# A change to a kernel

A Trainium2 kernel in raw Bass. Each change is traced through the code before it is run; then its result is given, and at the end why.

## The inputs

From the reference program:

~~~python
D_MODEL = 1024
BATCH = 1
SEQ = 512
DEPTH = 2
GRID_W = 64
CTX_LEN = 256
N_MIXERS = 2
RMS_EPS = 1e-6
RW_HEAD = 64
RW_WIDTH = D_MODEL
RW_HEADS = RW_WIDTH // RW_HEAD
W_LORA = 64
A_LORA = 64
RW_IN_COLS = 4 * RW_WIDTH + 2 * (W_LORA + A_LORA)
RW_MIX_COLS = 3 * RW_WIDTH + 2 * (W_LORA + A_LORA)
GN_EPS = 64e-5
DA_HEADS = 8
DA_HEAD = 64
DA_VHEAD = 2 * DA_HEAD
DA_QW = DA_HEADS * 2 * DA_HEAD
DA_VW = DA_HEADS * DA_VHEAD
DA_GW = DA_VW
DA_IN_COLS = 2 * DA_QW + DA_VW + DA_GW
SUBLN_EPS = 1e-5
ROPE_THETA = 10000.0
ROPE_FREQS = DA_HEAD // 4
Q_BLOCK = 128
N_A = (DEPTH + 1) // 2
N_B = DEPTH // 2
EPS = 1e-6
N_MOD = 9
GROUP_W = 256
MIX_W = 4 * GROUP_W
FNET_HEADS = 4
FNET_HD = GROUP_W // FNET_HEADS
MLA_HEADS = 4
QK_NOPE = 64
QK_ROPE = 32
AXIS_ROPE = QK_ROPE // 2
V_HD = 64
Q_RANK = 192
KV_RANK = 128
ROPE_BASE = 10000.0
SGU_HEADS = 4
SGU_HD = GROUP_W // SGU_HEADS
SGU_CHUNK = 128
POOL_WINDOWS = (2, 4, 8, 16)
POOL_GROUPS = len(POOL_WINDOWS)
D_FF = 2816
OFF_F = 0
def setup_inputs(seed=0):
    out = dict(first_inputs(seed))
    for name, value in second_inputs(seed + 1).items():
        if name != "x":
            out[name + "_2"] = value
    return out
def setup_inputs(seed=0):
    import zlib
    import numpy as np
    out = dict(_drawn_inputs(seed))
    spreads = {}
    factors = {'norm_g': 6.042,
     'rw_w2': 44.588,
     'rw_a0': 7.036,
     'rw_a2': 7.198,
     'rw_gn_g': 64.0,
     'rw_gn_b': 64.0,
     'da_qn': 42.377,
     'da_kn': 49.826,
     'da_lam': 8.0,
     'da_subln': 177.336,
     'ctx_2': 64.0,
     'c_ctx_2': 20.191,
     'g_ffn1_2': 21.368,
     'g_q_2': 200.0,
     'w_uq_2': 10.314,
     'g_kv_2': 200.0,
     'g_sgu_2': 29.208,
     'b_sgu_2': 200.0,
     's_pool_2': 22.52,
     'g_ffn2_2': 22.216,
     'rw_kk': 6.877,
     'b_ada_2': 8.0,
     'w13_ffn1_2': 4.157,
     'w2_ffn1_2': 4.194,
     'g_mix_2': 6.58,
     'w_in_2': 2.972,
     'w_fnet_2': 23.799,
     'w_ukv_2': 3.398,
     'w_sgu_2': 8.0,
     'w_pool_2': 8.0,
     'w_out_2': 2.939,
     'w13_ffn2_2': 4.161,
     'w2_ffn2_2': 4.17}
    for name, (base, spread) in spreads.items():
        noise = np.random.default_rng([zlib.crc32(name.encode()), seed]).standard_normal(out[name].shape)
        drawn = base * np.exp(spread * noise) if base else spread * noise
        out[name] = jnp.asarray(drawn.astype(out[name].dtype))
    for name, factor in factors.items():
        out[name] = (out[name] * factor).astype(out[name].dtype)
    return out
~~~

## The kernel

This version passes the check below. Parts that the changes do not touch are left out, as marked.

~~~python
import math
from contextlib import ExitStack
import concourse.bass as bass
import numpy as np
from concourse import mybir
from concourse.alu_op_type import AluOpType as ALU
F32 = mybir.dt.float32
F32R = mybir.dt.float32r
ACT = mybir.ActivationFunctionType
AX = mybir.AxisListType.X
P = 128
D = 1024
# ... lines 13 to 15 left out
T = LAT + CTX
NB = T // P
CH = 64
NCH = T // CH
HD = 64
# ... lines 21 to 23 left out
FT = D_FF // P
DEPTH = 2
# ... lines 26 to 29 left out
PSUM_BANK = 512
LATC = LAT // CH
ORDER = (
# ... lines 33 to 35 left out
def constant_tables():
    t = {}
    row, col = np.arange(P)[:, None], np.arange(P)[None, :]
# ... lines 39 to 41 left out
    def rotation(n, half, start=0):
# ... lines 43 to 53 left out
def wkv_tables():
    t = {}
    row, col = np.arange(P)[:, None] % CH, np.arange(CH)[None, :]
# ... lines 57 to 93 left out
        both = np.stack([np.cos(a) * s, -np.sin(a) * s], 0).reshape(2, L // P, P, L)
# ... lines 95 to 104 left out
    out, at = {}, 0
# ... lines 106 to 214 left out
        self.name, self.base, self.per = name, 1, 1
    def at(self, i, k):
        return self.per * i + (self.base + k)
# ... lines 218 to 220 left out
    def mark(self, ins, sig=None):
        sig = sig or self.own
# ... lines 223 to 225 left out
    def __call__(self, ins, sig=None):
        sig = self.mark(ins, sig)
        self.eng.wait_ge(sig.h, sig.at(self.i, self.count[sig]))
    def end(self, before={}):
        for sig, n in self.count.items():
            n -= before.get(sig, 0)
            assert n == sig.per, f"{sig.name}: {n} a turn, stated {sig.per}"
class RowNorm:
    def __init__(self, K, C, at, buf, sum_banks, pair=False):
        self.K, self.C, self.at, self.buf, self.sum_banks, self.pair = K, C, at, [b[:, 0:C] for b in buf], sum_banks, pair
        self.parts = BOTH if C == T else ((0, C // 2), (C // 2, C // 2))
        self.adds = KT - 3 if pair else KT - 2
        sig = K.sig
# ... lines 239 to 241 left out
        self.std, self.rec = K.small[:, 0:C // P], K.small[:, 8:8 + C // P]
    def tiles(self, p):
        c0, n = self.parts[p]
        return range(c0 // P, (c0 + n) // P)
    def square(self, act, k):
        if k > 2 and (k < KT - 1 or not self.pair):
            act.wait_ge(self.acc_ready.h, self.acc_ready.at(0, k - 2))
        self.K.nc.scalar.activation(self.buf[k and 1 + k % 2], self.K.x3(self.K.X)[:, k, 0:self.C], ACT.Square).then_inc(self.sq_ready.h, 1)
    def square_last(self, act, p):
# ... lines 251 to 253 left out
        self.K.nc.scalar.activation(self.buf[2][:, c0:c0 + n], self.K.x3(self.K.X)[:, KT - 1, c0:c0 + n], ACT.Square).then_inc(self.sq_ready.h, 1)
    def root_table(self, act):
        self.K.nc.scalar.activation(self.K.small[:, 500:501], self.K.const("eps")[:, 0:1], ACT.Sqrt)
    def add(self, dve, L, k):
        dve.wait_ge(self.sq_ready.h, self.sq_ready.at(0, k + 1))
        L(self.K.nc.vector.tensor_tensor(self.buf[0], self.buf[0], self.buf[1 + k % 2], ALU.add), self.acc_ready)
    def add_first(self, pool):
        for k in range(1, KT - 2):
# ... lines 262 to 264 left out
            self.K.nc.gpsimd.tensor_tensor(self.buf[0], self.buf[0], self.buf[1 + k % 2], ALU.add).then_inc(self.acc_ready.h, 1)
    def add_last(self, dve, p):
# ... lines 267 to 271 left out
        self.K.nc.vector.tensor_tensor(dst, dst, self.buf[1 if self.pair else 2][:, c0:c0 + n], ALU.add).then_inc(self.last_ready.h, 1)
    def root(self, act, p):
        act.wait_ge(self.sum_done.h, self.sum_done.at(0, p + 1))
        t = self.tiles(p)
        at = self.sum_at(p) + t[0]
        self.K.nc.scalar.activation(self.std[:, t[0]:t[-1] + 1], self.K.PS[:, at:at + len(t)], ACT.Sqrt, bias=self.K.const("eps")[:, 0:1],
                                    scale=1.0 / D).then_inc(self.std_ready.h, 1)
    def reciprocal(self, dve, L, p):
        dve.wait_ge(self.std_ready.h, self.std_ready.at(0, p + 1))
        t = self.tiles(p)
        L.mark(self.K.nc.vector.reciprocal(self.rec[:, t[0]:t[-1] + 1], self.std[:, t[0]:t[-1] + 1]), self.rec_ready)
    def sum_at(self, p):
        return 512 * self.sum_banks[p]
    def spread(self, pe, free, n):
        pe.wait_ge(*free)
        self.K.keep_awake(self.sum_banks[0], n)
        mm, PS, ones = self.K.nc.tensor.matmul, self.K.PS, self.K.const("ones")[:, 0:1]
        pe.wait_ge(self.acc_ready.h, self.acc_ready.at(0, self.adds))
        if self.pair:
            for p in range(2):
                for t in self.tiles(p):
                    mm(PS[:, self.sum_at(p) + t:self.sum_at(p) + t + 1], self.buf[0][:, t * P:t * P + P], ones, start=t == self.tiles(p)[0],
                       stop=False, skip_group_check=True)
        for p in range(2):
            pe.wait_ge(self.last_ready.h, self.last_ready.at(0, p + 1))
            src = self.buf[2 if self.pair else 0]
            for t in self.tiles(p):
                ins = mm(PS[:, self.sum_at(p) + t:self.sum_at(p) + t + 1], src[:, t * P:t * P + P], ones, start=not self.pair, stop=True,
                         skip_group_check=self.pair)
            ins.then_inc(self.sum_done.h, 1)
# ... lines 302 to 308 stand in the diff
        self.K.advance(self.adds, self.acc_ready)
        self.K.advance(2, self.last_ready, self.sum_done, self.std_ready, self.rec_ready)
        self.K.advance(1, self.rstd_done)
class Kernel:
    def __init__(self, nc, stack, dram):
# ... lines 314 to 325 left out
        self.PS = stack.enter_context(nc.psum_tensor("banks", [P, 8 * PSUM_BANK], F32))
        self.landing, = self.place("all", [("landing", 4096, F32, 44672)])
        self.land = [self.landing[:, 2048 * s:2048 * s + 2048] for s in range(2)]
    def sb(self, scope, name, n, dt=F32):
        return scope.enter_context(self.nc.sbuf_tensor(name, [P, n], dt))
# ... lines 331 to 350 left out
    def prefetch(self, sp, n, src):
        sp.dma_start(self.land[n], src).then_inc(self.sig(f"w_ready{n}", 16).h, 16)
    def keep_awake(self, b, n):
        for _ in range(n):
            self.nc.tensor.matmul(self.PS[:, b * 512:b * 512 + 256], self.const("ident"), self.consts[:, 0:256], start=True, stop=True)
    def sig(self, name, per=1):
        s = self.signals[name]
        s.per = per
        return s
# ... lines 360 to 362 left out
    def const(self, name):
        if name in self.wkv_at:
            at, n = self.wkv_at[name]
            return self.wkv_consts[:, at:at + n]
        at, n = self.const_at[name]
        return self.consts[:, at:at + n]
    def par(self, name):
        at, n = PARAM_AT[name]
# ... lines 371 to 374 left out
        out, at = [], 0
# ... lines 376 to 380 left out
    def opening(self):
        nc, PS = self.nc, self.PS
        X, HN = self.x3(self.X), self.x3(self.HN)
# ... lines 384 to 387 left out
        two = lambda k: slice(2 * k, 2 * k + 2)
# ... lines 389 to 396 left out
        std, rec = self.small[:, 0:8], self.small[:, 8:16]
# ... lines 398 to 401 left out
        ident, ones, eps = self.const("ident"), self.const("ones"), self.const("eps")[:, 0:1]
        bank = lambda b, n=512: PS[:, b * 512:b * 512 + n]
        row_bank, rstd_bank = bank(6, P), 4
        turn_bank = lambda s: bank((3, 7)[s % 2], P)
        mm, tt = nc.tensor.matmul, nc.vector.tensor_tensor
        sig = self.sig
# ... lines 408 to 446 left out
        with nc.Block() as block:
            @block.sync
            def _(sp):
# ... lines 450 to 452 left out
                for ready, col in zip(pair_w, (1, 0, 2, 3)):
                    sp.dma_start(W_pair[:, :, col * P:col * P + P], self.dram["rw_pair"][0][:, :, col * P:col * P + P]).then_inc(ready.h, 16)
# ... lines 455 to 457 left out
            def _(pe):
# ... lines 459 to 468 left out
                def tile_turn(s):
# ... lines 470 to 472 left out
                    nc.tensor.transpose(turn_bank(s), rows[:, s % 2], ident).then_inc(turned.h, 1)
# ... lines 474 to 477 left out
                pe.wait_ge(acc_ready.h, acc_ready.at(0, KT - 1))
                for b in range(NB):
                    ins = mm(bank(rstd_bank)[:, b:b + 1], HN[:, 0, b * P:b * P + P], ones[:, 0:1], start=True, stop=True)
                ins.then_inc(sum_done.h, 1)
# ... lines 482 to 488 stand in the diff
                    tile_turn(s)
                self.keep_awake(0, 2)
                pe.wait_ge(added.h, added.at(TILES - 2, 1))
                for k in range(KT):
# ... lines 493 to 504 left out
            def _(act):
# ... lines 506 to 520 left out
                nc.scalar.activation(std[:, 0:NB], bank(rstd_bank, NB), ACT.Sqrt, bias=eps, scale=1.0 / D).then_inc(std_ready.h, 1)
# ... lines 522 to 559 left out
            def _(dve):
# ... lines 561 to 575 left out
                def hat(k):
                    tt(HN[:, k], X[:, k], bank(rstd_bank, T), ALU.mult).then_inc(hat_ready.h, 1)
# ... lines 578 to 629 left out
    def linear(self, name, x, segs, gate, C_norm, norm_at, also):
        nc, PS, X = self.nc, self.PS, self.x3(self.X)
        C, G = segs[-1][0] + segs[-1][1], 4
# ... lines 633 to 638 left out
        src = self.dram[name]
        norm_buf = [self.arena[:, 20480 + T * n:20480 + T * n + T] for n in range(3)]
        norm = RowNorm(self, C_norm, norm_at, norm_buf, (0, 1))
        sig, mm = self.sig, nc.tensor.matmul
# ... lines 643 to 645 left out
        bank = lambda m, c0, n: PS[:, 2 * (m % 4) * 512 + c0:2 * (m % 4) * 512 + c0 + n]
        halves = lambda k: slice(2 * k, 2 * k + 2)
        with nc.Block() as block:
            @block.sync
            def _(sp):
                for dst, from_, ready in also["first"]:
                    sp.dma_start(dst, from_).then_inc(ready.h, 16)
                for g in range(2, G):
                    sp.wait_ge(w_lo.h, w_lo.at(0, 2 + g))
                    sp.dma_start(land[g], src[g]).then_inc(w_ready[g % 2].h, 16)
# ... lines 656 to 764 left out
    def ffn(self, layer, which, segs, m, gain, tag, following):
        nc, PS, X = self.nc, self.PS, self.x3(self.X)
        C = segs[-1][0] + segs[-1][1]
# ... lines 768 to 835 left out
        half = self.small[:, 32:48].rearrange("p (k c) -> p k c", c=2)
        tt, stt, mm = nc.vector.tensor_tensor, nc.vector.scalar_tensor_tensor, nc.tensor.matmul
        bank = lambda b, n=H: PS[:, b * 512:b * 512 + n]
        spans = [(0, C)] if C <= 512 else [(0, H), (H, H)]
        sig = self.sig
# ... lines 841 to 846 left out
        sil_ready, g_ready, ghi, glo = sig("silu_a_ready0"), sig("g_full_ready0"), sig("g_hi_ready0"), sig("g_lo_ready")
# ... lines 848 to 865 left out
        with nc.Block() as block:
            @block.sync
            def _(sp):
                for n, (kind, u, j) in list(enumerate(loads))[2:]:
                    sp.wait_ge(wlo.h, wlo.at(0, last_slot[n - 2] + 1))
                    if kind == "g":
                        src = self.dram[f"w13_{which}"][layer, u // (FT // 2), u % (FT // 2)].rearrange("p k n -> p (k n)")
                    else:
                        src = self.dram[f"w2_{which}"][layer, 2 * u + j]
                    sp.dma_start(land[n % 2], src).then_inc(w_ready[n % 2].h, 16)
# ... lines 876 to 974 left out
            def _(act):
# ... lines 976 to 985 left out
                def gate_half(u, h, src):
                    if u >= 2:
                        act.wait_ge(glo.h, glo.at(0, u - 1))
                    nc.scalar.activation(SG[u % 2][:, h * H:h * H + H], src, ACT.Silu).then_inc(sil_ready.h, 1)
                def g_high(u):
                    act.wait_ge(g_ready.h, g_ready.at(0, 2 * u + 2))
# ... lines 992 to 1004 left out
                def after(n):
# ... lines 1006 to 1019 left out
                    elif strassen and part == P6:
                        done()
                        act.wait_ge(g_ready.h, g_ready.at(0, 2 * u - 1))
# ... lines 1023 to 1025 left out
                    elif strassen and part == P7:
                        done()
                        act.wait_ge(g_ready.h, g_ready.at(0, 2 * u))
# ... lines 1029 to 1068 left out
            def _(dve):
# ... lines 1070 to 1085 left out
                def gated(u, h, value):
                    g = SG[u % 2][:, h * H:h * H + H]
                    dve.wait_ge(sil_ready.h, sil_ready.at(0, 2 * u + h + 1))
                    tt(g, g, value, ALU.mult).then_inc(g_ready.h, 1)
# ... lines 1090 to 1153 left out
                stt(A, scale, 1.0, gain.unsqueeze(2).broadcast_to([P, KT, 2]), ALU.add, ALU.mult).then_inc(gain_ready.h, 1)
# ... lines 1155 to 1201 left out
    def final(self, gain):
        nc, PS, X = self.nc, self.PS, self.x3(self.X)
# ... lines 1204 to 1206 left out
        with nc.Block() as block:
            @block.vector
            def _(dve):
                for k in range(KT):
                    nc.vector.scalar_tensor_tensor(out[:, k], X[:, k, 0:LAT], gain[:, k:k + 1], PS[:, 6 * 512:7 * 512], ALU.mult, ALU.mult).then_inc(made.h, 1)
# ... lines 1212 to 1226 left out
        some, more, lo, h0, h1, wlo = self.overlay("rwkv", [
            ("rw_x_hi", 6 * T, y), ("rw_x_hi2", 2 * T, land), ("rw_x_lo", KT * T, 0), ("rw_w_hi0", KT * P, land + 2 * T),
            ("rw_w_hi1", KT * P, land + 2 * T + KT * P), ("rw_w_lo", 4096, KT * T)])
# ... lines 1230 to 1234 left out
    def rwkv(self):
        nc, PS = self.nc, self.PS
        blk, ident = self.const("head_ones"), self.const("ident")
# ... lines 1238 to 1240 left out
        two = lambda ap: ap.rearrange("p (d n) -> p d n", d=2)
# ... lines 1242 to 1249 left out
        KR = a[6].rearrange("p (w d n) -> p w d n", w=2, n=T)
        Kt, Rt, kb, bb = KR[:, 0], KR[:, 1], two(a[7]), two(a[8])
# ... lines 1252 to 1261 left out
        with_own, without = (E2[:, 0, :, 1:65], E2[:, 1, :, 0:64]), (E2[:, 0, :, 0:64], E2[:, 1, :, 1:65])
# ... lines 1263 to 1266 left out
        MK = [t.rearrange("p (b h d w n) -> p b h d w n", b=3, h=2, d=2, w=2) for t in (MK0, MK1)]
        XR = [t.rearrange("p (b d w h n) -> p b d w h n", b=3, d=2, w=2, h=2) for t in (XR0, XR1)]
        As = [t.rearrange("p (h b d n) -> p h b d n", h=2, b=3, d=2) for t in (As0, As1)]
        GK = [t.rearrange("p (b d h x n) -> p b d h x n", b=3, d=2, h=2, x=2) for t in (GK0, GK1)]
        kbb = [t.rearrange("p (b x h n) -> p b x h n", b=3, x=4, h=2) for t in (ZT0, ZT1)]
        Zs = [t[:, 0:768].rearrange("p (c b d n) -> p c b d n", c=2, b=3, d=2) for t in (ZT0, ZT1)]
        Ts = [t[:, 768:1536].rearrange("p (b d c n) -> p b d c n", b=3, d=2, c=2) for t in (ZT0, ZT1)]
        Vt = [t.rearrange("p (b h n) -> p b h n", b=3, h=2) for t in (Vt0, Vt1)]
        EPc = [self.small[:, 400 + 24 * s:424 + 24 * s].rearrange("p (c b d) -> p c b d", c=2, d=2) for s in range(2)]
        kstd, krec, ostd, orec = (self.small[:, 448 + 12 * s:460 + 12 * s] for s in range(4))
        more = self.small[:, 64:64 + 56].rearrange("p (i n) -> p i n", n=7)
        pair = self.par("pair").rearrange("p (i n) -> p i n", n=12)
        bank = lambda b, n=512: PS[:, b * 512:b * 512 + n]
        banks2 = lambda b: PS[:, b * 512:b * 512 + 1024].rearrange("p (h n) -> p h n", n=512)
        half = lambda x: slice(HD * x, HD * x + HD)
        tok = lambda ch: slice(ch * CH, ch * CH + CH)
        bds = [(b, d) for b in range(3) for d in range(2)]
        tiles = [(x, y) for x in range(2) for y in range(2)]
        sig = self.sig
# ... lines 1286 to 1290 left out
        ksq_ready, kss_done, kstd_ready = sig("k_square_ready"), sig("k_sum_done"), sig("k_norm_ready")
        krec_ready, kbc_done, kkn_ready = sig("k_rstd_ready"), sig("k_rstd_broadcast", 2), sig("k_normed")
        bsq_ready, bsum_done, streams, bon_ready = sig("bonus_ready"), sig("bonus_sum_done"), sig("streams_ready"), sig("bonus_taken")
        am_done, am_masked = sig("am_done", 24), sig("am_masked", 6)
        as_done, as_ready = sig("as_done", 8), sig("as_ready", 2)
# ... lines 1296 to 1305 stand in the diff
        oscan_done, o_ready, osum_done = sig("o_scan_done", 2), sig("o_ready"), sig("o_sum_done")
        o_centred, osq_ready, ovar_done, ostd_ready = sig("o_centred"), sig("o_square_ready"), sig("o_var_done"), sig("o_std_ready")
        orec_ready, obc_done, o_scaled = sig("o_rstd_ready"), sig("o_rstd_broadcast", 2), sig("o_scaled")
        pair_done = sig("pair_done")
        shifted_in, tanh_ready = sig("lora_shifted"), sig("lora_tanh_ready")
# ... lines 1311 to 1328 left out
        mm, tt, stt = nc.tensor.matmul, nc.vector.tensor_tensor, nc.vector.scalar_tensor_tensor
# ... lines 1330 to 1334 left out
        with nc.Block() as block:
# ... lines 1336 to 1378 left out
            def _(pool):
# ... lines 1380 to 1383 left out
                for i in range(PAIRS):
                    for j in range(3):
                        for e in range(2):
                            raw = MK[e][:, j].rearrange("p h d w n -> p h (d w n)")
                            pool.wait_ge(mk_copied.h, mk_copied.at(i, 2 * j + e + 1))
                            nc.gpsimd.tensor_tensor(raw, raw, mask_kb.unsqueeze(1).broadcast_to([P, 2, 256]), ALU.mult).then_inc(mk_masked.h, 1)
# ... lines 1390 to 1394 left out
            def _(pe):
                def project(i, j):
                    b, col = proj_bank[j], columns_of[j]
# ... lines 1398 to 1428 left out
                def broadcast(b, stat, done):
                    for n in range(NB):
                        for h in range(2):
                            ins = mm(PS[half(h), b * 512 + n * P:b * 512 + n * P + P], stat[:, 2 * n + h:2 * n + h + 1].broadcast_to([P, HD]),
                                     ident, start=True, stop=True)
# ... lines 1434 to 1501 left out
                def tile_turn(n):
# ... lines 1503 to 1505 left out
                    nc.tensor.transpose(bank(7, P), rows[:, n % 2], ident).then_inc(turned.h, 1)
                    yield 0.3
                def beside_last_scan(i):
# ... lines 1509 to 1518 left out
                    yield from tile_rows(1)
                    yield from tile_turn(1)
                    pe.wait_ge(orec_ready.h, orec_ready.at(i - 1, 1))
                    yield from broadcast(2, orec, obc_done)
# ... lines 1523 to 1549 stand in the diff
                def level_t(i, e):
                    for n, (b, d) in enumerate(bds):
                        ins = nc.tensor.transpose(bank(4 * e + 2, 768)[:, n * P:n * P + P],
                                                  XR[e][:, b, d, 0].rearrange("p h n -> p (h n)"), ident)
                    ins.then_inc(t_done.h, 1)
# ... lines 1555 to 1569 stand in the diff
                        for n, src in enumerate((kb[:, 0, sl], kb[:, 1, sl], bb[:, 0, sl], bb[:, 1, sl])):
# ... lines 1571 to 1590 stand in the diff
                        for c, h in tiles:
                            mm(bank(4 * e + c)[half(h), n * CH:n * CH + CH], GK[e][half(c), b, d, h, 1], kbb[e][half(c), b, 2 + d, h],
                               start=True, stop=True)
                        for c, h in tiles:
                            mm(bank(4 * e + 2 + c)[half(h), n * CH:n * CH + CH], kbb[e][half(c), b, d, h], Vt[e][half(c), b, h],
                               start=True, stop=False)
                        for c, h in tiles:
                            ins = mm(bank(4 * e + 2 + c)[half(h), n * CH:n * CH + CH], kbb[e][half(c), b, 2 + d, h],
                                     GK[e][half(c), b, d, h, 0], start=False, stop=True)
                            if n == 5:
                                ins.then_inc(mn_done.h, 1)
                def outputs(i):
                    for e in range(2):
# ... lines 1604 to 1607 left out
                        for b in range(3):
                            for c, h in tiles:
                                mm(bank(2 + c)[half(h), b * CH:b * CH + CH], Vt[e][half(c), b, h], MK[e][half(c), b, h, 0, 1],
                                   start=True, stop=False)
                            for d in range(2):
                                for c, h in tiles:
                                    ins = mm(bank(2 + c)[half(h), b * CH:b * CH + CH], GK[e][half(c), b, d, h, 0], XR[e][half(c), b, d, 1, h],
# ... lines 1615 to 1618 left out
                        for n, (b, d) in enumerate(bds):
                            for c, h in tiles:
                                ins = mm(bank(4 + c)[half(h), n * CH:n * CH + CH], GK[e][half(c), b, d, h, 1], XR[e][half(c), b, d, 1, h],
# ... lines 1622 to 1625 left out
                def blocks_of(i):
# ... lines 1627 to 1639 left out
                    for l in range(5):
                        for e in range(2):
# ... lines 1642 to 1645 left out
                            if 1 <= l <= 3:
                                pe.wait_ge(tm_ready.h, tm_ready.at(i, 2 * (l - 1) + e + 1))
                            if l == 4:
                                pe.wait_ge(g_ready.h, g_ready.at(i, e + 1))
# ... lines 1650 to 1668 left out
                    for e in range(2):
                        pe.wait_ge(y_ready.h, y_ready.at(i, e + 1))
                        pe.wait_ge(y2_ready.h, y2_ready.at(i, e + 1))
                        pe.wait_ge(hat_ready.h, hat_ready.at(i, 2 + e + 1))
                        transitions(i, e)
                def scan_of(i, fill):
# ... lines 1675 to 1677 left out
                    for n, (s, d) in enumerate(steps):
                        if n >= 2:
                            pe.wait_ge(state_ready.h, state_ready.at(i, n - 1))
                        to, before = ORDER[d][s], ORDER[d][s - 1]
# ... lines 1682 to 1720 left out
            def _(act):
# ... lines 1722 to 1729 left out
                def take_projection(i, j):
# ... lines 1731 to 1733 left out
                    nc.scalar.activation(U[:, j, LAT + 3:T + 3], PS[:, b + LAT:b + T], ACT.Copy, scale=half_mu).then_inc(u_copied.h, 1)
# ... lines 1735 to 1740 left out
                def deviations(gn):
                    act.wait_ge(ovar_done.h, ovar_done.at(gn, 1))
                    nc.scalar.activation(ostd, bank(2, 12), ACT.Sqrt, bias=eps[:, 2:3], scale=1.0 / HD).then_inc(ostd_ready.h, 1)
# ... lines 1744 to 1775 left out
                def blocks_of(i):
                    for j in range(3):
                        for e in range(2):
                            act.wait_ge(am_done.h, am_done.at(i, 4 * (2 * j + e) + 4))
                            nc.scalar.copy(MK[e][:, j].rearrange("p h d w n -> p h (d w n)"), banks2(4 * e)[:, :, 0:256]).then_inc(mk_copied.h, 1)
                    for e in range(2):
                        act.wait_ge(as_done.h, as_done.at(i, 4 * e + 4))
                        nc.scalar.copy(As[e].rearrange("p h b d n -> p h (b d n)"), banks2(4 * e + 2)[:, :, 0:384]).then_inc(as_ready.h, 1)
                    for l in range(5):
                        for e in range(2):
                            act.wait_ge(t_done.h, t_done.at(i, 2 * l + e + 1))
# ... lines 1787 to 1800 stand in the diff
                        src, dst = banks2(bnk) if n == 2 else bank(bnk).unsqueeze(1), kbb[e][:, b:b + n]
                        act.wait_ge(hat_done.h, hat_done.at(i, m))
                        act.wait_ge(xz_done.h, xz_done.at(i, 32 + 4 * e + 4))
                        nc.scalar.copy(dst[:, :, 0:2].rearrange("p b x h n -> p b (x h n)"), src[:, :, 0:2 * P])
                        nc.scalar.mul(dst[:, :, 2:4].rearrange("p b x h n -> p b (x h n)"), src[:, :, 2 * P:4 * P], -1.0).then_inc(hat_ready.h, 1)
# ... lines 1806 to 1813 stand in the diff
                        if i > 1:
                            act.wait_ge(y_stashed.h, y_stashed.at(i - 2, 16))
                        nc.scalar.copy(Y[i][:, 3 * e * P:3 * (e + 1) * P].rearrange("p (b c n) -> p c b n", c=2, n=CH),
                                       banks2(2)[:, :, 0:192].rearrange("p c (b n) -> p c b n", n=CH)).then_inc(o_copied.h, 1)
                act.wait_ge(pads.h, pads.at(0, 1))
# ... lines 1819 to 1841 left out
            def _(dve):
# ... lines 1843 to 1851 left out
                def shifted(i, j, dst, ready, L):
# ... lines 1853 to 1855 left out
                    L.mark(stt(dst[:, 0:LAT], PS[:, b:b + LAT], keep, tmp[:, 0:LAT], ALU.mult, ALU.add))
                    L(stt(dst[:, LAT:T], PS[:, b + LAT:b + T], keep, tmp[:, LAT + 2:T + 2], ALU.mult, ALU.add), ready)
# ... lines 1858 to 1883 left out
                def beside_scan(nxt, gn, L):
# ... lines 1885 to 1943 left out
                    L.mark(tt(bb[:, 0], aD[:, 0], kkn, ALU.mult))
                    yield 40
                    L(tt(bb[:, 1], aD[:, 1], kkn, ALU.mult))
                    L.mark(tt(bb[:, 0], bb[:, 0], E3[:, 0], ALU.mult))
                    yield 42
                    L.mark(tt(bb[:, 1], bb[:, 1], E3[:, 1], ALU.mult), streams)
# ... lines 1950 to 1969 left out
                def blocks_of(i, L):
                    heads = lambda m: m.unsqueeze(1).broadcast_to([P, 2, *m.shape[1:]])
                    for j in range(3):
                        for e in range(2):
                            dve.wait_ge(am_done.h, am_done.at(i, 4 * (2 * j + e) + 4))
                            src = banks2(4 * e + 2)
                            L(tt(XR[e][:, j].rearrange("p d w h n -> p h (d w) n"), src[:, :, 0:256].rearrange("p h (x n) -> p h x n", n=CH),
                                 heads(mask_bb), ALU.mult), am_masked)
                            if j == 2:
                                X_ = XR[e].rearrange("p b d w h n -> p (b d) w h n")[:, :, 0]
                                L.mark(tt(X_, X_, eye.unsqueeze(1).unsqueeze(1).broadcast_to([P, 6, 2, CH]), ALU.add), x_ready)
                    for l in range(5):
                        for e in range(2):
                            dve.wait_ge(z_done.h, z_done.at(i, 4 * (2 * l + e) + 4))
                            L.mark(tt(Zs[e].rearrange("p c b d n -> p c b (d n)"), banks2(4 * e)[:, :, 0:384].rearrange("p c (b n) -> p c b n", b=3),
                                      levels[:, l].unsqueeze(1).unsqueeze(1).broadcast_to([P, 2, 3, 2 * CH]), ALU.mult), z_masked)
                            if i + 1 < PAIRS and (l, e) in ((2, 0), (3, 0), (4, 0), (4, 1)):
                                remainder(i + 1, (K_, R_)[l // 4], (l - 2) % 2 if l < 4 else e, L)
                        for e in range(2):
                            dve.wait_ge(xz_done.h, xz_done.at(i, 4 * (2 * l + e) + 4))
# ... lines 1990 to 1996 stand in the diff
                        part = lambda t: t[:, :, 3 * e:3 * e + 3].rearrange("p c b d n -> p c (b d) n")
                        of = lambda b: banks2(b)[:, :, 0:384].rearrange("p c (x n) -> p c x n", n=CH)
                        L.mark(tt(part(Mst), of(4 * e), eye.unsqueeze(1).unsqueeze(1).broadcast_to([P, 2, 6, CH]), ALU.add))
                        ep = EPc[i % 2][:, :, 3 * e:3 * e + 3].rearrange("p c b d -> p c (b d)").unsqueeze(3).broadcast_to([P, 2, 6, CH])
                        L.mark(tt(part(Nall), of(4 * e + 2), ep, ALU.mult), block_ready)
                def scan_of(i, fill, L):
                    due = next(fill)
                    for n, (s, d) in enumerate(steps):
                        dve.wait_ge(scan_done.h, scan_done.at(i, 2 * n + 2))
                        c, b = ORDER[d][s] % 2, ORDER[d][s] // 2
                        L.mark(stt(Nall[:, c, b, d], bank(d)[:, 0:CH], EPc[i % 2][:, c, b, d:d + 1], Nall[:, c, b, d], ALU.mult, ALU.add), state_ready)
# ... lines 2008 to 2032 left out
                L(tt(mods, mods, self.par("ada_b")[:, 16:48].unsqueeze(2).broadcast_to([P, 4 * ADA, 2]), ALU.add), ada_added)
# ... lines 2034 to 2039 left out
        self.advance(PAIRS, w_hi, w_lo, *w_ready, lw_ready, proj_done, u_copied, gate_ready, lora_done, rates_ready, fac_ready, ls_ready,
                     exp_ready, k_ready, r_ready, v_ready, ksq_ready, kss_done, kstd_ready, krec_ready, kbc_done, kkn_ready,
                     bsq_ready, bsum_done, streams, bon_ready, am_done, am_masked, mk_copied, mk_masked, as_done, as_ready, x_ready, z_done, z_masked, xz_done,
# ... lines 2043 to 2045 left out
    def diff_attention(self, gain, shift, scale_by):
        nc, PS = self.nc, self.PS
        HN = self.x3(self.HN)
        blk, ones, ident, eps = (self.const(n) for n in ("head_ones", "ones", "ident", "eps"))
# ... lines 2050 to 2065 left out
        AT = AT.rearrange("p (s t n) -> p s t n", s=2, n=P)
# ... lines 2067 to 2078 left out
        std, rec, ssq, ostd, orec = small[:, 0:20], small[:, 20:40], small[:, 40:44], small[:, 44:48], small[:, 48:52]
        neg_lam, subln = small[:, 392:393], small[:, 393:394]
        stat = small[:, 400:400 + 64].rearrange("p (s q n) -> p s q n", s=2, n=8)
        bank = lambda b, n=512: PS[:, b * 512:b * 512 + n]
# ... lines 2083 to 2089 left out
        half = lambda c: slice(HD * c, HD * c + HD)
        mm, tt, stt = nc.tensor.matmul, nc.vector.tensor_tensor, nc.vector.scalar_tensor_tensor
        sig = self.sig
# ... lines 2093 to 2116 left out
        at, n_rope = self.phase_at["rope_da"]
        with nc.Block() as block:
            @block.sync
            def _(sp):
# ... lines 2121 to 2126 left out
                def ada_weights(n):
                    to, loaded, _ = ada_home(n)
# ... lines 2129 to 2132 left out
                    sp.dma_start(to, self.dram[f"ada2_w{n // 18}"][n % 18]).then_inc(loaded.h, 16)
# ... lines 2134 to 2157 left out
            def _(pe):
# ... lines 2159 to 2250 left out
                def broadcast(b, n_blocks, first):
                    for t in range(n_blocks):
                        for c in range(2):
                            col = first + 2 * t + c
# ... lines 2255 to 2300 left out
                def ada_turn(n):
                    pe.wait_ge(rows_copied.h, rows_copied.at(n, 1))
                    nc.tensor.transpose(ada_bank, rows[:, n % 2], ident).then_inc(turned.h, 1)
# ... lines 2304 to 2374 left out
            def _(act):
# ... lines 2376 to 2391 left out
                def deviations(i):
                    act.wait_ge(stat_done.h, stat_done.at(i, 1))
                    nc.scalar.activation(std, bank(7 if i else 0, 20), ACT.Sqrt, bias=eps[:, 0:1], scale=1.0 / HD).then_inc(std_ready.h, 1)
# ... lines 2395 to 2523 left out
            def _(dve):
# ... lines 2525 to 2571 left out
                stt(A, scale_by, 1.0, gain.unsqueeze(2).broadcast_to([P, KT, 2]), ALU.add, ALU.mult).then_inc(gain_ready.h, 1)
# ... lines 2573 to 2669 left out
    def mixing(self, layer, last, gain, shift, scale, gate, following):
        nc, PS = self.nc, self.PS
        segs = LATENT if last else BOTH
        C = segs[-1][0] + segs[-1][1]
        nb, S = C // P, len(segs)
        X, HH, HL = self.x3(self.X), self.x3(self.HH), self.x3(self.HL)
        ones, ident, blk, eps, rot = (self.const(n) for n in ("ones", "ident", "head_ones", "eps", "rot_mla"))
# ... lines 2677 to 2702 left out
        Z, QH, KH, Pr, AT, Vt, ZC = self.carve(self.arena, [12 * T, 4 * T, 4 * T, 2 * T, 2 * T, NB * 256, NB * 512])
        Z, QH, KH, Pr, AT = (t.rearrange("p (k n) -> p k n", n=T) for t in (Z, QH, KH, Pr, AT))
        Vt, VT = Vt.rearrange("p (t n) -> p t n", n=256), ZC[:, 0:NB * 256].rearrange("p (t j n) -> p t j n", j=2, n=P)
        ZC = ZC.rearrange("p (t j w n) -> p t j w n", j=2, w=2, n=P)
# ... lines 2707 to 2717 left out
        bank = lambda b, n=512: PS[:, b * 512:b * 512 + n]
        half = lambda c: slice(HD * c, HD * c + HD)
        qs = lambda qt: slice(qt * P, qt * P + P)
        mm, tt, stt = nc.tensor.matmul, nc.vector.tensor_tensor, nc.vector.scalar_tensor_tensor
# ... lines 2722 to 2736 left out
        sig = self.sig
# ... lines 2738 to 2760 left out
        with nc.Block() as block:
# ... lines 2762 to 2822 left out
            def _(pe):
# ... lines 2824 to 2956 left out
                for h in range(4):
                    pe.wait_ge(head_out.h, head_out.at(0, 7 if h < 2 else 8))
                    mm(PS[0:96, h * 512:h * 512 + LAT], rot[0:96, 0:96], QH[0:96, h, 0:LAT], start=True, stop=True).then_inc(q_rot.h, 1)
# ... lines 2960 to 2990 left out
            def _(act):
# ... lines 2992 to 3047 left out
                def take_head(i):
                    b = 2 * (i % 3)
                    act.wait_ge(head_done.h, head_done.at(0, i + 1))
                    dst, src = (QH[0:96, i, 0:C], PS[0:96, b * 512:b * 512 + C]) if i < 4 else (KH[0:64, i - 4], PS[0:64, b * 512:b * 512 + T])
                    nc.scalar.copy(dst, src).then_inc(head_out.h, 1)
# ... lines 3053 to 3057 left out
                for t in range(NB):
                    act.wait_ge(v_done.h, v_done.at(0, t + 1))
                    nc.scalar.copy(Vt[:, t], bank(4 + t % 2, 256)).then_inc(v_out.h, 1)
# ... lines 3061 to 3251 left out
def build(nc, dram):
    with ExitStack() as stack:
        K = Kernel(nc, stack, dram)
# ... lines 3255 to 3289 left out
def packed(i):
# ... lines 3291 to 3299 left out
    C = D
# ... lines 3301 to 3315 left out
        two = w2[:, 20:22].transpose(0, 2, 3, 1, 4).reshape(DEPTH, 1, P, 2048)
# ... lines 3317 to 3324 left out
    for src, dst in ((a["w_fnet_2"], fn), (a["w_pool_2"], pool)):
# ... lines 3326 to 3328 left out
    side = lambda m: m.transpose(0, 2, 1, 3).reshape(DEPTH, P, -1)
# ... lines 3330 to 3358 left out
def kernel(**inputs):
# ... lines 3360 to 3363 left out
    dram = {n: nc.dram_tensor(f"in_{n}", v.shape, F32, kind="ExternalInput").ap() for n, v in arrays.items()}
    dram["y_stash"] = nc.dram_tensor("y_stash", (P, 6 * T), F32, kind="Internal").ap()
    dram["out"] = nc.dram_tensor("out_t", (P, KT, LAT), F32, kind="ExternalOutput").ap()
# ... lines 3367 to 3370 left out
~~~

## The check

Each version is built for the chip and then run in the instruction-level simulator with its race detector on. The run must end, and the outputs must be finite and agree with the reference within bounds. A version can fail by a data race, a semaphore race, a deadlock, NaN or inf, wrong values, a read of memory that it has not written, or a refusal by the build. The simulator fills memory that was never written with NaN and refuses most reads of bytes that still belong to an earlier tile.

## Change 1, to the kernel above

~~~diff
--- before.py
+++ after.py
@@ -302,7 +302,7 @@
         for p in range(2):
             pe.wait_ge(self.rec_ready.h, self.rec_ready.at(0, p + 1))
             for t in self.tiles(p):
-                ins = mm(PS[:, self.at + t * P:self.at + t * P + P], self.rec[:, t:t + 1].broadcast_to([P, P]), self.K.const("ident"), start=True, stop=True)
+                ins = self.K.nc.tensor.transpose(PS[:, self.at + t * P:self.at + t * P + P], self.rec[:, t:t + 1].broadcast_to([P, P]), self.K.const("ident"))
         ins.then_inc(self.rstd_done.h, 1)
     def end(self):
         self.K.advance(KT + 1, self.sq_ready)
@@ -482,7 +482,7 @@
                 self.keep_awake(0, 1)
                 pe.wait_ge(rec_ready.h, rec_ready.at(0, 1))
                 for b in range(NB):
-                    ins = mm(bank(rstd_bank, T)[:, b * P:b * P + P], rec[:, b:b + 1].broadcast_to([P, P]), ident, start=True, stop=True)
+                    ins = nc.tensor.transpose(bank(rstd_bank, T)[:, b * P:b * P + P], rec[:, b:b + 1].broadcast_to([P, P]), ident)
                 ins.then_inc(rstd_done.h, 1)
                 for s in range(1, TILES):
                     tile_rows(s)
@@ -1296,10 +1296,10 @@
         mk_copied, mk_masked = sig("mk_copied", 6), sig("mk_masked", 6)
         x_ready, z_done, z_masked, xz_done = sig("x_ready", 12), sig("z_done", 40), sig("z_masked", 10), sig("xz_done", 40)
         t_done, t_ready = sig("t_done", 10), sig("t_ready", 10)
-        tr_done, tm_ready = sig("tr_done", 6), sig("tm_ready", 6)
+        tr_done, tm_ready = sig("tr_done", 30), sig("tm_ready", 6)
         hat_done, hat_ready = sig("hat_done", 4), sig("hat_ready", 4)
-        g_done, g_ready = sig("g_done", 4), sig("g_ready", 2)
-        y_done, y_ready, y2_done, y2_ready = sig("y_done", 4), sig("y_ready", 2), sig("y2_done", 4), sig("y2_ready", 2)
+        g_done, g_ready = sig("g_done", 8), sig("g_ready", 2)
+        y_done, y_ready, y2_done, y2_ready = sig("y_done", 8), sig("y_ready", 2), sig("y2_done", 8), sig("y2_ready", 2)
         mn_done, block_ready = sig("mn_done", 8), sig("block_ready", 2)
         o_done, o_copied, rt_ready, mk_summed = sig("o_done", 16), sig("o_copied", 2), sig("rt_ready", 2), sig("mk_summed", 2)
         scan_done, state_ready = sig("scan_done", 44), sig("state_ready", 22)
@@ -1523,27 +1523,38 @@
                     for n in range(2, 5):
                         yield from tile_rows(n)
                         yield from tile_turn(n)
+                def side(b, c, h):
+                    return c ^ h if b < 2 else c
                 def first_products(i, e, j):
                     for q in range(4):
                         d, src, ba, col = q % 2, (kb, bb)[q // 2], 4 * e + 2 * (q // 2), 128 * (q % 2)
-                        for h, c in tiles:
-                            t = tok(2 * (3 * e + j) + c)
-                            ins = mm(bank(ba + h)[half(c), col:col + 2 * CH].rearrange("p (w n) -> p w n", w=2),
-                                     src[half(h), d, t], KR[half(h), :, d, t], start=True, stop=True)
-                            if q == 3:
-                                ins.then_inc(am_done.h, 1)
+                        if q < 2 or j == 2:
+                            for h, c in tiles:
+                                t = tok(2 * (3 * e + j) + c)
+                                ins = mm(bank(ba + h)[half(c), col:col + 2 * CH].rearrange("p (w n) -> p w n", w=2),
+                                         src[half(h), d, t], KR[half(h), :, d, t], start=True, stop=True)
+                                if q == 3:
+                                    ins.then_inc(am_done.h, 1)
+                            continue
+                        for w in range(2):
+                            for h, c in tiles:
+                                t = tok(2 * (3 * e + j) + c)
+                                ins = mm(bank(ba + h)[half(c if w else c ^ h), col + CH * w:col + CH * w + CH],
+                                         src[half(h), d, t], KR[half(h), w, d, t], start=True, stop=True)
+                                if q == 3 and w:
+                                    ins.then_inc(am_done.h, 1)
                 def inverse_seed(i, e):
                     for n, (b, d) in enumerate(bds):
                         for h, c in tiles:
                             t = tok(2 * (3 * e + b) + c)
-                            ins = mm(bank(4 * e + 2 + h)[half(c), n * CH:n * CH + CH], Kt[half(h), d, t], bb[half(h), d, t],
+                            ins = mm(bank(4 * e + 2 + h)[half(side(b, c, h)), n * CH:n * CH + CH], Kt[half(h), d, t], bb[half(h), d, t],
                                      start=True, stop=True)
                             if n == 5:
                                 ins.then_inc(as_done.h, 1)
                 def level_z(i, e):
                     for n, (b, d) in enumerate(bds):
                         for c, h in tiles:
-                            ins = mm(bank(4 * e + c)[half(h), n * CH:n * CH + CH], As[e][half(c), h, b, d], XR[e][half(c), b, d, 0, h],
+                            ins = mm(bank(4 * e + (side(b, c, h) ^ h))[half(h), n * CH:n * CH + CH], As[e][half(side(b, c, h)), h, b, d], XR[e][half(side(b, c, h)), b, d, 0, h],
                                      start=True, stop=True)
                             if n == 5:
                                 ins.then_inc(z_done.h, 1)
@@ -1555,15 +1566,24 @@
                 def level_xz(i, e):
                     for n, (b, d) in enumerate(bds):
                         for h, c in tiles:
-                            ins = mm(bank(4 * e + h)[half(c), n * CH:n * CH + CH], Ts[e][half(h), b, d, c], Zs[e][half(h), c, b, d],
+                            ins = mm(bank(4 * e + h)[half(side(b, c, h)), n * CH:n * CH + CH], Ts[e][half(h), b, d, side(b, c, h)], Zs[e][half(h), side(b, c, h) ^ h, b, d],
                                      start=True, stop=True)
                             if n == 5:
                                 ins.then_inc(xz_done.h, 1)
                 def time_major(i, e, b):
                     sl = slice((3 * e + b) * P, (3 * e + b + 1) * P)
-                    for n, src in enumerate((Kt[:, 0, sl], Kt[:, 1, sl], v[:, sl])):
-                        ins = nc.tensor.transpose(bank(4 * e + 2)[:, n * P:n * P + P], src, ident)
-                    ins.then_inc(tr_done.h, 1)
+                    if b == 2:
+                        for n, src in enumerate((Kt[:, 0, sl], Kt[:, 1, sl], v[:, sl])):
+                            ins = nc.tensor.transpose(bank(4 * e + 2)[:, n * P:n * P + P], src, ident)
+                        ins.then_inc(tr_done.h, 5)
+                        return
+                    for d in range(2):
+                        for h, c in tiles:
+                            ins = mm(bank(4 * e + 2 + h)[half(c ^ h), HD * d:HD * d + HD], Kt[half(h), d, tok(2 * (3 * e + b) + c)],
+                                     ident[half(h), half(h)], start=True, stop=True)
+                            if d:
+                                ins.then_inc(tr_done.h, 1)
+                    nc.tensor.transpose(bank(4 * e + 2)[:, 2 * P:3 * P], v[:, sl], ident).then_inc(tr_done.h, 1)
                 def time_major_hats(i, e, bs, bnk):
                     for m, b in enumerate(bs):
                         sl = slice((3 * e + b) * P, (3 * e + b + 1) * P)
@@ -1571,20 +1591,19 @@
                             ins = nc.tensor.transpose(bank(bnk + m)[:, n * P:n * P + P], src, ident)
                     ins.then_inc(hat_done.h, 1)
                 def g_products(i, e):
-                    for n, (b, d, h) in enumerate((b, d, h) for b, d in bds for h in range(2)):
-                        for c in range(2):
-                            ins = mm(bank(4 * e + 2, 768)[half(c), n * CH:n * CH + CH], MK[e][half(c), b, h, d, 0], Vt[e][half(c), b, h],
+                    for x, (b, d) in enumerate(bds):
+                        for c, h in tiles:
+                            ins = mm(bank(4 * e + 2 + h)[half(side(b, c, h)), x * CH:x * CH + CH], MK[e][half(c), b, h, d, 0], Vt[e][half(c), b, h],
                                      start=True, stop=True)
-                            if n == 11:
+                            if x == 5:
                                 ins.then_inc(g_done.h, 1)
                 def y_products(i, e, bs, done):
-                    ns = [(b, d, h) for b in bs for d in range(2) for h in range(2)]
-                    for b, d, h in ns:
-                        n = 4 * b + 2 * d + h
-                        for c in range(2):
-                            ins = mm(bank(4 * e, 1536)[half(c), n * P:n * P + P], XR[e][half(c), b, d, 0, h],
-                                     GK[e][half(c), b, d, h].rearrange("p x n -> p (x n)"), start=True, stop=True)
-                            if (b, d, h) == ns[-1]:
+                    for b, d in ((b, d) for b in bs for d in range(2)):
+                        for c, h in tiles:
+                            to = bank(4 * e + h)[half(c), (2 * b + d) * P:(2 * b + d + 1) * P] if b < 2 else bank(4 * e + 2)[half(c), (2 * d + h) * P:(2 * d + h + 1) * P]
+                            ins = mm(to, XR[e][half(side(b, c, h)), b, d, 0, h],
+                                     GK[e][half(side(b, c, h)), b, d, h].rearrange("p x n -> p (x n)"), start=True, stop=True)
+                            if (b, d) == (bs[-1], 1):
                                 ins.then_inc(done.h, 1)
                 def transitions(i, e):
                     for n, (b, d) in enumerate(bds):
@@ -1787,14 +1806,18 @@
                             nc.scalar.copy(Ts[e].rearrange("p b d c n -> p (b d c n)"), bank(4 * e + 2, 768)).then_inc(t_ready.h, 1)
                         for e in range(2):
                             if l <= 2:
-                                act.wait_ge(tr_done.h, tr_done.at(i, 2 * l + e + 1))
-                                nc.scalar.copy(GK[e][:, l, :, :, 1].rearrange("p d h n -> p (d h) n"),
-                                               bank(4 * e + 2, 2 * P).rearrange("p (x n) -> p x n", n=HD))
+                                act.wait_ge(tr_done.h, tr_done.at(i, 5 * (2 * l + e) + 5))
+                                if l < 2:
+                                    nc.scalar.copy(GK[e][:, l, :, :, 1].rearrange("p d h n -> p h d n"),
+                                                   banks2(4 * e + 2)[:, :, 0:P].rearrange("p h (d n) -> p h d n", n=HD))
+                                else:
+                                    nc.scalar.copy(GK[e][:, l, :, :, 1].rearrange("p d h n -> p (d h) n"),
+                                                   bank(4 * e + 2, 2 * P).rearrange("p (x n) -> p x n", n=HD))
                                 nc.scalar.copy(Vt[e][:, l].rearrange("p h n -> p (h n)"), bank(4 * e + 2)[:, 2 * P:3 * P]).then_inc(tm_ready.h, 1)
                             if l == 3:
-                                act.wait_ge(g_done.h, g_done.at(i, 2 * e + 2))
-                                nc.scalar.copy(GK[e][:, :, :, :, 0].rearrange("p b d h n -> p (b d h) n"),
-                                               bank(4 * e + 2, 768).rearrange("p (x n) -> p x n", n=HD)).then_inc(g_ready.h, 1)
+                                act.wait_ge(g_done.h, g_done.at(i, 4 * e + 4))
+                                nc.scalar.copy(GK[e][:, :, :, :, 0].rearrange("p b d h n -> p h (b d) n"),
+                                               banks2(4 * e + 2)[:, :, 0:384].rearrange("p h (x n) -> p h x n", n=HD)).then_inc(g_ready.h, 1)
                         if i + 1 < PAIRS and l in (1, 2):
                             head(i + 1, (K_, R_)[l - 1])
                     def take_hats(e, b, n, bnk, m):
@@ -1806,8 +1829,9 @@
                     for e in range(2):
                         take_hats(e, 0, 2, 4 * e + 2, e + 1)
                     for e in range(2):
-                        act.wait_ge(y_done.h, y_done.at(i, 2 * e + 2))
-                        nc.scalar.copy(GK[e][:, 0:2].rearrange("p b d h x n -> p (b d h x n)"), bank(4 * e, 1024)).then_inc(y_ready.h, 1)
+                        act.wait_ge(y_done.h, y_done.at(i, 4 * e + 4))
+                        nc.scalar.copy(GK[e][:, 0:2].rearrange("p b d h x n -> p h (b d) (x n)"),
+                                       banks2(4 * e).rearrange("p h (y n) -> p h y n", n=P)).then_inc(y_ready.h, 1)
                         take_hats(e, 2, 1, 4 * e + 3, 2 + e + 1)
                     for e in range(2):
                         act.wait_ge(o_done.h, o_done.at(i, 8 * e + 4))
@@ -1990,7 +2014,7 @@
                             X_ = XR[e].rearrange("p b d w h n -> p h (b d) w n")[:, :, :, 0]
                             L.mark(tt(X_, X_, banks2(4 * e)[:, :, 0:384].rearrange("p h (x n) -> p h x n", n=CH), ALU.subtract), x_ready)
                     for e in range(2):
-                        dve.wait_ge(y2_done.h, y2_done.at(i, 2 * e + 2))
+                        dve.wait_ge(y2_done.h, y2_done.at(i, 4 * e + 4))
                         L.mark(nc.vector.tensor_copy(GK[e][:, 2].rearrange("p d h x n -> p (d h x n)"), bank(4 * e + 2)), y2_ready)
                     for e in range(2):
                         dve.wait_ge(mn_done.h, mn_done.at(i, 4 * e + 4))
~~~

### Trace

1. Hunks in order.
- H1, H2: the rstd broadcast `mm(..., rec.broadcast_to([P, P]), ident)` becomes `transpose` into the same PSUM columns. `rstd_done` is unchanged.
- H3: per-turn counts change: `tr_done` 6→30; `g_done`, `y_done`, `y2_done` 4→8.
- H4: new `side`; `first_products` splits q=2,3 for j<2 by w; `inverse_seed` and `level_z` move partition halves and banks.
- H5: `level_xz` uses `side`; `time_major` for b<2 uses matmuls into banks 4e+2+h and a transpose of v into bank 4e+2.
- H6: `g_products` writes banks 4e+2+h; `y_products` writes banks 4e+h (b<2) or 4e+2 (b=2).
- H7, H8: ACT waits and copy layouts into GK.
- H9: the DVE wait on `y2_done`.

2. H1, H2. The old matmul gives lhsT.T @ ident, so out[m,n] = rec[n,t]. The transpose of in[p,f] = rec[p,t] gives the same values. The operands are fp32 in SBUF and the output is fp32 in PSUM, 128 columns inside one bank. Whether the builder takes a step-0 input on `transpose`, the Trainium skill does not say.

3. Counts.
- `tr_done`: b<2 gives 4 (`if d:`) + 1 = 5, and b=2 gives 5 at once. Six calls make 30. The waits `5*(2l+e)+5` are 5, 10, …, 30, each at the end of a call.
- `g_done`: `x == 5` over four tiles gives 4 per e, 8 in all, with waits 4 and 8.
- `y_done`, `y2_done`: 4 per call, with waits 4 and 8.
- `am_done`: `q == 3 and w` gives 4; j=2 gives 4; the total is 6×4 = 24.
- Matmuls complete in program order (the Trainium skill, "TensorE: Matmul & The Clock Gate"), so each total names one instruction. No count hangs.

4. Layout for b<2, with s = c^h.
- `first_products` w=0 writes bank ba+h, half s. The DVE copy maps bank h to XR[.., w, h], so X(c,h) lies at half(s). w=1 stays at half(c), which `outputs` expects in `XR[e][half(c), b, d, 1, h]`.
- All four (bank, half) pairs are written for each w, so no region is left unwritten.
- `inverse_seed` puts As(c,h) at half(s), slot h.
- `level_z` reads both operands at half(s) and writes bank 4e+(s^h) = 4e+c, half(h). For b=2 it reads half(c) and writes bank 4e+(c^h), so the Zs slot is c^h.
- `level_t` transposes [partition s, column h] to Ts[half(h), b, d, s].
- `level_xz` reads `Ts[.., side]` and Zs slot `side ^ h`, which is c for b<2 and c^h for b=2. Both match the writes. The output goes to bank h, half(side), which is where X lies.
- The masks cannot be checked in full, since most of `wkv_tables` is left out. The printed `% CH` makes rows repeat per half.

5. GK path.
- `time_major` puts Kt(c,h) transposed in bank 4e+2+h, half(c^h), columns 64d. ACT reads `banks2(4e+2)[:, :, 0:P]` as h d n, which matches.
- v goes to columns 256:384 of bank 4e+2, unswizzled, which agrees with `Vt[e][half(c), b, h]`.
- `g_products` writes half(side), column 64x. ACT reads 0:384 as h (b d) n, which matches.
- `y_products` reads XR and GK both at half(side) and writes half(c), so the swizzle is undone for `transitions`. Columns (2b+d)·128 reach 512 and fill banks 4e and 4e+1. The b=2 call keeps offsets (2d+h)·128 in bank 4e+2.
- The values agree throughout.

6. Row tiles against banks. The Trainium skill, "PSUM — Partial Sum Buffer", states that different row tiles may not use one bank at the same time and that software must synchronise them. It measured the error for one bank × quadrant. Queue order is not such a synchronisation. In the passing `first_products`, `inverse_seed`, `level_z`, `level_xz`, `transitions` and `outputs`, the bank index always equals the row half of the operands. The old `g_products` and `y_products` put both row halves into one bank, but row c only ever wrote partitions half(c), so no quadrant saw two row tiles. The test is therefore, for matmuls of one tiling mode, one row tile per bank × partition half within an unsynchronised run.

7. `level_z`, for e=0. Does bank 0, half(h), receive a single row tile?
- n=0..3 (b=0,1): the bank is c and the row is c^h. (0,0) writes bank 0 half 0 from row 0. (0,1) writes bank 0 half 1 from row 1. (1,0) writes bank 1 half 0 from row 1. (1,1) writes bank 1 half 1 from row 0.
- n=4,5 (b=2): the bank is c^h and the row is c. (0,0) writes bank 0 half 0 from row 0. (0,1) writes bank 1 half 1 from row 0. (1,0) writes bank 1 half 0 from row 1. (1,1) writes bank 0 half 1 from row 1.
- Every pair agrees, which is the purpose of `side ^ h`.

8. `g_products`. The bank is 4e+2+h, the partitions are half(side) and the row is c. The order is `for c, h in tiles`.
- x=0..3: (0,0) writes bank 2 half 0 from row 0. (0,1) writes bank 3 half 1 from row 0. (1,0) writes bank 2 half 1 from row 1. (1,1) writes bank 3 half 0 from row 1.
- x=4,5 (side = c): (0,0) writes bank 2 half 0 from row 0. (0,1) writes bank 3 half 0 from row 0. (1,0) writes bank 2 half 1 from row 1. (1,1) writes bank 3 half 1 from row 1.
- Bank 2 is consistent. Bank 3 is not. At x=3, (1,1) writes bank 3 half 0 from row 1, columns 192:256. Two matmuls later, x=4 (0,1) writes bank 3 half 0 from row 0, columns 256:320.
- Half 1 changes from row 0 at x=3 to row 1 at x=4 in the same way.
- The function holds no wait between x=3 and x=4, and the only increments are at `x == 5`. The one matmul in between is also on row 0, so it does not hold back (0,1) behind the row-1 matmul.
- Different columns of one bank × quadrant still collide. This is an unordered pair of writes from different row tiles, and bank 7 repeats it for e=1.

9. Remaining places.
- `y_products` b<2: bank h, half c gets row c^h for all (b,d), which is consistent. For b=2, bank 4e+2, half c gets row c.
- `time_major`, `inverse_seed`, `level_xz` and `first_products` all have bank index equal to row h.
- The v transpose spans both row halves, so it shares array rows with the matmuls before it. It writes columns they do not touch.
- `time_major` now also writes bank 4e+3 and `y_products` changes its bank split. Both stay inside banks that `level_t` and the old calls already used. The PE waits before these calls are partly left out.
- Operands of the new matmuls start at the same half (`Kt[half(h)]` with `ident[half(h), half(h)]`), and outputs start at 0 or 64. No SBUF growth.

10. Weighing. Counts and layouts close, so a deadlock or wrong values from indexing are not expected. The build risk on the step-0 transpose input is unsupported by any printed rule. The bank 4e+3 conflict in `g_products` is fixed in the instruction stream, is reached at level 3 of pair 0, and is present on every schedule. The forecast is a PSUM bank conflict reported as a data race.

Verdict before the run: it fails with a data race (chance of passing: 30 in 100).

### Result

The version failed with a data race.

~~~text
PsumBankConflict: PSUM bank conflict (core 0): PE WRITE(banks) and the earlier PE WRITE(banks) both use PSUM bank 3, partitions 0-31, and nothing orders them: the earlier instruction is PE instruction #1105 and engine PE is only synchronized with PE instructions through #1035. PSUM collision: two Tensor Engine matmuls from different row tiles (stationary operands at SBUF partitions 64 and 0, tiling mode 64x64) write the same PSUM bank quadrant (partitions 0-63 and 0-63) without ordering. The PE array runs different row tiles of one tiling mode concurrently; on trn2 this is NRT error 1004 (PSUM_COLLISION) at 4 or more fp32 columns per matmul and silently wrong sums at 1-2 columns.
Prior Instruction I-1893 :  PE Matmult out=[dt.float32@banks_set+1728:[[4096, 64], [1, 64]]] in=[dt.float32@x_res_set+398796:[[6144, 64], [1, 64]], dt.float32@arena_first_set+1631616:[[25216, 64], [1, 64]]] start_tensor_calc=True stop_tensor_calc=True tile_size=(64, 64) tile_position=(64, 0) 
Current Instruction I-1895 :  PE Matmult out=[dt.float32@banks_set+1792:[[4096, 64], [1, 64]]] in=[dt.float32@x_res_set+5708:[[6144, 64], [1, 64]], dt.float32@arena_first_set+18176:[[25216, 64], [1, 64]]] start_tensor_calc=True stop_tensor_calc=True tile_size=(64, 64) tile_position=(0, 0) 
~~~

## Trying a fix

Step 8 found this: I-1893 is the x=3 row-64 product at `banks` offset 1728, I-1895 the x=4 row-0 product at 1792, both in bank 3. Both b=2 heads need bank 2, whose half c already belongs to row c; ACT must follow.

~~~diff
--- before.py
+++ after.py
@@ -1594,5 +1594,6 @@
                     for x, (b, d) in enumerate(bds):
                         for c, h in tiles:
-                            ins = mm(bank(4 * e + 2 + h)[half(side(b, c, h)), x * CH:x * CH + CH], MK[e][half(c), b, h, d, 0], Vt[e][half(c), b, h],
+                            to = bank(4 * e + 2 + h)[half(c ^ h), x * CH:x * CH + CH] if b < 2 else bank(4 * e + 2)[half(c), (4 + 2 * d + h) * CH:(5 + 2 * d + h) * CH]
+                            ins = mm(to, MK[e][half(c), b, h, d, 0], Vt[e][half(c), b, h],
                                      start=True, stop=True)
                             if x == 5:
@@ -1817,6 +1818,8 @@
                             if l == 3:
                                 act.wait_ge(g_done.h, g_done.at(i, 4 * e + 4))
-                                nc.scalar.copy(GK[e][:, :, :, :, 0].rearrange("p b d h n -> p h (b d) n"),
-                                               banks2(4 * e + 2)[:, :, 0:384].rearrange("p h (x n) -> p h x n", n=HD)).then_inc(g_ready.h, 1)
+                                nc.scalar.copy(GK[e][:, 0:2, :, :, 0].rearrange("p b d h n -> p h (b d) n"),
+                                               banks2(4 * e + 2)[:, :, 0:256].rearrange("p h (x n) -> p h x n", n=HD))
+                                nc.scalar.copy(GK[e][:, 2, :, :, 0].rearrange("p d h n -> p (d h) n"),
+                                               bank(4 * e + 2)[:, 2 * P:4 * P].rearrange("p (x n) -> p x n", n=HD)).then_inc(g_ready.h, 1)
                         if i + 1 < PAIRS and l in (1, 2):
                             head(i + 1, (K_, R_)[l - 1])
~~~

Bank 4e+2 now takes row c on half c throughout, and bank 4e+3 takes row c on half c^1 for b<2 only, so neither quadrant changes row tile. Columns 256:512 hold b=2 in (d, h) order, as the second ACT copy reads them. The counts stay at 4 per e. The new risk is the split copy's layout; later `y_products` and `transitions`, unreached before, rest on waits partly left out. Chance of passing: 83 in 100.

The patched version passed the check.

The run confirms that with the b=2 products in bank 4e+2 the check finds no fault; the patched version was not run on a chip. It cures the fault by bank layout, with no wait added, at the price of a second ACT copy per e. "Both b=2 heads need bank 2" is too strong: h=0 was there already, and for h=1 a PE wait, between x=3 and x=4, on the completion of the x=3 products would also order the writes.

## Why change 1 failed

The rule is the one that step 6 cites: matmuls from different row tiles of one tiling mode may not write one bank × quadrant without synchronisation, even at different columns. Before the change row c of `g_products` wrote only `half(c)`, so no quadrant saw two row tiles.

A run on a chip may fail too, if the two writes overlap in time: the message gives NRT error 1004 at 4 or more fp32 columns per matmul, and these write 64.

The trace in hindsight. Step 8 decided it, using the test set in step 6.

The version built and ran, so the doubt in step 2 about the step-0 `transpose` input is settled for the builder. The patched version differs only in `g_products` and its copy, which supports the counts and layouts of steps 3 to 5, 7 and 9 in the simulator, apart from the b=2 layout of `g_products` in step 5, which the repair replaced.

The mask remark in step 4, the bank reuse in step 9 and "level 3 of pair 0" in step 10 rested on left-out lines. No second fault showed.

To carry over. When a change moves the banks, output partitions or operand rows of row-tiled matmuls, tabulate bank, output partitions and operand row for every trip, above all where the layout switches inside a loop. Two row tiles of one tiling mode may write the same bank × quadrant only if a wait or an explicit drain (a draining barrier has one) holds the later write until the earlier one has completed.
